# A change to a kernel

A Trainium2 kernel in raw Bass. Each change is traced through the code before it is run; then its result is given, and at the end why.

## The inputs

From the reference program:

~~~python
D_MODEL = 1024
BATCH = 1
SEQ = 1024
DEPTH = 2
N_A = DEPTH // 2
N_B = DEPTH - N_A
RET_HEADS = 4
RET_QK_DIM = D_MODEL // RET_HEADS
RET_V_DIM = 2 * D_MODEL // RET_HEADS
RET_CHUNK = 128
ROPE_BASE = 10000.0
RET_IN_WIDTH = 2 * RET_HEADS * RET_QK_DIM + 2 * RET_HEADS * RET_V_DIM
FOX_HEADS = 16
FOX_HEAD_DIM = D_MODEL // FOX_HEADS
Q_BLOCK = 128
FORGET_BIAS_CENTER = 2.0
D_FF = 4 * D_MODEL
EPS = 1e-6
MAX_POS_OFFSET = 4096
kernel_name = "yoco_retention_forgetting_attention_adaln"
_drawn_inputs = setup_inputs
def setup_inputs(seed: int = 0) -> dict:
    key = jax.random.key(seed)
    ks = jax.random.split(key, 24)
    f32 = jnp.float32
    D = D_MODEL
    def w(k, shape, fan_in, s=1.0):
        return jax.random.normal(k, shape, f32) * (s * fan_in ** -0.5)
    def gain(k, shape):
        return 1.0 + 0.02 * jax.random.normal(k, shape, f32)
    x = jax.random.normal(ks[0], (BATCH, SEQ, D), f32)
    c = jax.random.normal(ks[1], (BATCH, D), f32)
    offset = jax.random.randint(ks[2], (BATCH, 1), 0, MAX_POS_OFFSET, dtype=jnp.int32)
    positions = offset + jnp.arange(SEQ, dtype=jnp.int32)[None, :]
    return {
        "x": x,
        "c": c,
        "positions": positions,
        "norm_mix_gain": gain(ks[3], (DEPTH, D)),
        "norm_mlp_gain": gain(ks[4], (DEPTH, D)),
        "w_ada": w(ks[5], (DEPTH, D, 6 * D), D, 0.5),
        "b_ada": 0.02 * jax.random.normal(ks[6], (DEPTH, 6 * D), f32),
        "w_mlp_in": w(ks[7], (DEPTH, D, D_FF), D),
        "w_mlp_out": w(ks[8], (DEPTH, D_FF, D), D_FF),
        "ret_w_in": w(ks[9], (N_A, D, RET_IN_WIDTH), D),
        "ret_norm_gain": gain(ks[10], (N_A, RET_HEADS, RET_V_DIM)),
        "ret_w_out": w(ks[11], (N_A, RET_HEADS * RET_V_DIM, D), RET_HEADS * RET_V_DIM),
        "kv_norm_gain": gain(ks[12], (D,)),
        "kv_w_ada": w(ks[13], (D, 2 * D), D, 0.5),
        "kv_b_ada": 0.02 * jax.random.normal(ks[14], (2 * D,), f32),
        "kv_w": w(ks[15], (D, 2 * D + FOX_HEADS), D),
        "forget_bias": FORGET_BIAS_CENTER + 0.1 * jax.random.normal(ks[16], (FOX_HEADS,), f32),
        "k_norm_gain": gain(ks[17], (FOX_HEAD_DIM,)),
        "fox_w_in": w(ks[18], (N_B, D, 2 * D), D),
        "q_norm_gain": gain(ks[19], (N_B, FOX_HEAD_DIM)),
        "fox_w_out": w(ks[20], (N_B, D, D), D),
    }
def setup_inputs(seed=0):
    import zlib
    import numpy as np
    out = dict(_drawn_inputs(seed))
    spreads = {}
    factors = {'norm_mix_gain': 7.494,
     'norm_mlp_gain': 4.746,
     'ret_norm_gain': 8.0,
     'kv_norm_gain': 31.413,
     'kv_b_ada': 8.0,
     'forget_bias': 8.0,
     'k_norm_gain': 32.922,
     'q_norm_gain': 32.906}
    for name, (base, spread) in spreads.items():
        noise = np.random.default_rng([zlib.crc32(name.encode()), seed]).standard_normal(out[name].shape)
        drawn = base * np.exp(spread * noise) if base else spread * noise
        out[name] = __import__('jax').numpy.asarray(drawn.astype(out[name].dtype))
    for name, factor in factors.items():
        out[name] = (out[name] * factor).astype(out[name].dtype)
    return out
~~~

## The kernel

This version passes the check below. Parts that the changes do not touch are left out, as marked.

~~~python
from contextlib import ExitStack
import numpy as np
import concourse.bass as bass
from concourse import mybir
ALU = mybir.AluOpType
ACT = mybir.ActivationFunctionType
AX = mybir.AxisListType
F32 = mybir.dt.float32
F32R = mybir.dt.float32r
BF16 = mybir.dt.bfloat16
I32 = mybir.dt.int32
P = 128
D = 1024
S = 1024
KT = D // P
HALF = 512
RET_HEADS = 4
RET_DK = D // RET_HEADS
RET_DV = 2 * D // RET_HEADS
# ... lines 20 to 24 left out
W_QK, W_V = 0, 8
# ... lines 26 to 31 left out
A_QK, A_V, A_MLP0 = 8, 24, 56
# ... lines 33 to 36 left out
Z_RET, Z_MLP0, Z_FOX, Z_MLP1 = 0, 32, 36, 52
ZR_MLP1 = 36
# ... lines 39 to 44 stand in the diff
    def add(self, ins):
        ins.then_inc(self.sem, 1)
# ... lines 47 to 50 left out
    def loop(self, i, per, ahead=0):
        self.start, self.per = self.n, per
        self.run = i * per + ahead * per
# ... lines 54 to 57 left out
def build(nc, x, vec_a, vec_b, forget_bias, positions, w_ada, kv_w_ada, w_mlp_in, w_mlp_out, ret_w_in,
          ret_w_out, kv_w, fox_w_in, fox_w_out, ret_decay, out):
    with ExitStack() as ctx:
        def sem(name):
            return ctx.enter_context(nc.semaphore(name))
        def sb(name, shape, dt=F32):
            return ctx.enter_context(nc.sbuf_tensor(name, shape, dt))
        def region(nbytes, *layouts):
            base, sets = nc.sbuf_base, []
            for layout in layouts:
                with ExitStack() as scope:
                    sets.append([scope.enter_context(nc.sbuf_tensor(n, s, d)) for n, s, d in layout])
# ... lines 70 to 101 left out
        (misc,), (sq_high,), (q1_first, k1_first) = region(
            20 * 1024, [("misc", [P, 5, S], F32)], [("sq_high", [P, 2, S], F32R)], [("q1_first", [P, S], F32R), ("k1_first", [P, S], F32R)])
# ... lines 104 to 111 left out
        ada = sb("ada", [P, 112])
        bias_a = sb("bias_a", [P, 112])
        vec = sb("vec", [P, 67])
        c_act = sb("c_act", [P, KT])
        lane_sum = sb("lane_sum", [P, P])
        ada_lanes = sb("ada_lanes", [P, 32])
        mod = sb("mod", [P, 5, KT])
# ... lines 119 to 128 left out
        wf_raw = low_tiles[:, 1, 2 * P:3 * P].rearrange("p (k n) -> p k n", n=FOX_HEADS)
        relu_out = low_tiles[:]
# ... lines 131 to 137 stand in the diff
        slabs = (slab_h[:], slab_m, slab_s, slab_t[:])
        y_ret = misc[:, 0:2, :].rearrange("p a (b n) -> p (a b) n", n=HALF)
        y_sq = misc[:, 2, :].rearrange("p (b n) -> p b n", n=HALF)
        z_ret = misc[:, 3, :].rearrange("p (b n) -> p b n", n=HALF)
        rstd_ret = misc[:, 4, 0:HALF]
        y_acc = misc[:, 4, HALF:S]
        probs = misc[:, 0:4, :].rearrange("p a (b n) -> p (a b) n", n=HALF)
        y_fox = misc[:, 4, :]
        fv_first = stage[:, 4, :].rearrange("p (b n) -> p b n", n=P)
        qk_hi = misc[:, 3:5, :].bitcast(F32R)
# ... lines 148 to 151 left out
        f_hi_row, f_lo_row, plus_row = (misc[0:FOX_HEADS, n, :] for n in (1, 0, 2))
# ... lines 153 to 157 left out
        ada_ps, ada_ps_v, ada_ps_g = bank[6], bank[0], bank[3]
# ... lines 159 to 168 left out
        def h_temp(b, pos):
# ... lines 170 to 174 left out
            return misc[:, 2 + pos % 4 // 2, half(pos % 2)]
# ... lines 176 to 185 left out
        x_s = scratch("x_s", (KT, P, S))
        gate_k_s, gate_q_s = scratch("gate_k_s", (FOX_HEADS, 6, S)), scratch("gate_q_s", (FOX_HEADS, 4, S))
        const_ready, mean_ready = sem("const_ready"), sem("mean_ready")
        small_loaded, pos_loaded = sem("small_loaded"), sem("pos_loaded")
        stage_dma = [sem(f"stage_dma{i}") for i in range(8)]
        w_loaded = [sem(f"w_loaded{i}") for i in range(2)]
# ... lines 192 to 198 stand in the diff
        d_full, d_free = sem("d_full"), sem("d_free")
        sq_ready, sq_used, stat_full = sem("sq_ready"), sem("sq_used"), sem("stat_full")
        var_ready, rstd_done = sem("var_ready"), sem("rstd_done")
        xn_ready, h_hi_done, h_lo_done = sem("xn_ready"), sem("h_hi_done"), sem("h_lo_done")
        dve_step = sem("dve_step")
        vec_ps, vec_sb, mod_done = sem("vec_ps"), sem("vec_sb"), sem("mod_done")
        ada_acc_done, ada_ps_done, ada_read = sem("ada_acc_done"), sem("ada_ps_done"), sem("ada_read")
        ada_turned = sem("ada_turned")
        angle_ready, c_trig_done = sem("angle_ready"), sem("c_trig_done")
        rot_done = sem("rot_done")
# ... lines 209 to 298 left out
        V_ORDER, FV_ORDER = (0, 1, 2, 3, 4, 5, 6, 7), (2, 3, 4, 5, 6, 7, 0, 1)
# ... lines 300 to 304 left out
        FIRST_SRC = (1, 2, 4, 1, 2, 4)
        ring_of, pieces_of, holder, src_of, src_holder = [], [], {}, [], {}
        for b, kh in enumerate(SLABS):
            for i in range(7):
                mine = []
                for part in range(kh // 2):
# ... lines 311 to 314 left out
                    src = FIRST_SRC[e] if e < len(FIRST_SRC) else e % 4
# ... lines 316 to 323 left out
        for n, (b, i) in enumerate(P_OF):
# ... lines 325 to 327 left out
            for m in range(4):
                for at in ADDS[i]:
                    before = tile_adds.get((at, m), 0)
                    n_add += 1
                    adds_of.setdefault((n, m), []).append((at, before, n_add))
                    tile_adds[at, m] = n_add
        N_MID, N_ADD = n_mid, n_add
        def ring_a(t, slot):
            if slot == RING_X:
                return xa_hi[:] if t is w_hi else xa_lo[:]
            return t[:, slot // 2, slot % 2 * S:slot % 2 * S + S]
        def ring_b(t, slot):
            if slot == RING_X:
                return xb_hi[:] if t is z_hi else xb_lo[:]
# ... lines 342 to 344 left out
        A11, A12, A21, A22, S1 = range(5)
        PROD_A = (A11, A12, A11, S1, A21, A12, A22)
# ... lines 347 to 352 stand in the diff
            return 7 * (PAIRS_BEFORE[ph] + q) + n
        def copied(ph, q, n):
# ... lines 355 to 359 left out
        def quarter(hf, kh):
            return (slice(None), slice(4 * kh, 4 * kh + 4), half(hf))
        def raw_part(q, m, first, count):
            return w_raw[:, q % 2, :].rearrange("p (k u n) -> p u k n", u=2, n=P)[:, m, first:first + count, :]
        def split_part(t, first, count, n=HALF):
            flat = t[:].rearrange("p a n -> p (a n)")[:, first * HALF:(first + count) * HALF]
            return flat.rearrange("p (k n) -> p k n", n=n)
        def sum_rows(first, count):
            return xT[:, 4 + first:4 + first + count, half(1)]
        def gate_sum_rows(first, count):
            return misc[:, 3:5, :].rearrange("p a (b n) -> p (a b) n", n=HALF)[:, first:first + count, :]
        def in_batch(q, b, rows=sum_rows):
            raw = (lambda: raw_part(q, 0, 0, 8), lambda: rows(0, 2), lambda: rows(2, 2),
                   lambda: raw_part(q, 1, 4, 4))[b]()
            first, count, n = ((0, 2, P), (2, 2, HALF), (4, 2, HALF), (6, 1, P))[b]
# ... lines 375 to 429 left out
        def _(sp):
# ... lines 431 to 433 left out
            def load_pair(p, slot, src, first=False):
                if not first:
                    sp.wait_ge(lo_done, p - 1)
                dst = w_raw[:, slot, :].rearrange("p (k m) -> p k m", k=src.shape[1])
                sp.dma_start(dst, src).then_inc(w_loaded[slot], 16)
            def in_pair(w, col):
                return in_w(w)[:, :, bass.ds(col, 256)]
            def out_pair(w, row, j):
                rows = w[bass.ds(row, 512), :].rearrange("(k p) n -> p k n", p=P)
# ... lines 443 to 455 stand in the diff
                        col = w * D + g * 256
                        sp.dma_start(slabs[g][:, w, 4 * x:4 * x + 4, :], in_w(w_ada[0])[:, 4 * x:4 * x + 4, col:col + 256])\
                          .then_inc(slab_loaded[g][x if g < 3 else 0], 16)
            sp.wait_ge(stage_dma[4], 16)
            sp.wait_ge(mean_ready, 1)
            load_pair(0, 0, in_pair(ret_w_in, 0), first=True)
# ... lines 462 to 466 left out
            sp.wait_ge(a_full, 7)
# ... lines 468 to 494 stand in the diff
                else:
                    sp.wait_ge(split_lo_done, in_split(0, q - 2, 3))
                dst = w_raw[:, q % 2, :].rearrange("p (k m) -> p k m", k=KT)
# ... lines 498 to 518 stand in the diff
                sp.dma_start(xT[quarter(n // 2, n % 2)], x_quarter(n // 2, n % 2)).then_inc(x_moved[n], 16)
            with sp.Fori(1, RET_HEADS) as h:
                for j in range(2):
                    load_pair(h * 2 + (W_RET + j), j, out_pair(ret_w_out, h * 512, j))
            def mlp_loads(base, layer, d_end):
                for j in range(2):
                    load_pair(base + j, j, in_pair(w_mlp_in[layer], 256 * j))
# ... lines 526 to 528 left out
                def load_in(q):
# ... lines 530 to 533 left out
                    dst = w_raw[:, q % 2, :].rearrange("p (k m) -> p k m", k=KT)
                    sp.dma_start(dst, in_pair(w_mlp_in[layer], 512 + 256 * q)).then_inc(in_loaded[q % 2], 16)
# ... lines 536 to 546 left out
                def load_a(b, n, parts=(0, 1)):
                    kh, mh, kp = SLABS[b], n // 2, n % 2
                    row, each = (0, 16)[b] * P, kh // 2
                    src = w_mlp_out[layer][row:row + 2 * kh * P, mh * HALF:mh * HALF + HALF]
                    src = src.rearrange("(k two p) n -> two p k n", two=2, p=P)[kp]
                    for x in parts:
                        dst = blk_a[n][:, x * each * HALF:(x + 1) * each * HALF].rearrange("p (k n) -> p k n", n=HALF)
                        sp.dma_start(dst, src[:, x * each:x * each + each, :]).then_inc(blk_a_loaded[n][x], 16)
# ... lines 555 to 601 left out
            for g in range(2):
                for j in range(2):
                    load_pair(g * 2 + (W_FOX + j), j, out_pair(fox_w_out, g * 512, j))
                for h in range(9) if g == 0 else range(9, FOX_HEADS):
                    if h == 0:
                        sp.wait_ge(h_part_free, 1)
                        for dst, src in head_parts(1)[:4]:
                            sp.dma_start(dst, src).then_inc(second_qk_loaded, 16)
# ... lines 610 to 619 left out
        def _(pool):
# ... lines 621 to 626 left out
            for m in (ident, ident_b):
                if m is ident_b:
                    for t in range(3, 8):
                        pool.dma_start(xin[t], x[t * P:(t + 1) * P, :]).then_inc(stage_dma[t], 16)
                    pool.dma_start(misc[:, 4, :].bitcast(I32), positions.partition_broadcast(P)).then_inc(pos_loaded, 16)
# ... lines 632 to 641 left out
            def spill_v(dst, unit, a_base, order):
                for n in range(4):
                    slot = T_SLOT + n % 2
                    wait_run(a_free, unit * 8 + (a_base + 2 * n + 2))
                    rows = dst[order[2 * n] * P:(order[2 * n] + 2) * P, bass.ds(unit * HALF, HALF)]
# ... lines 647 to 649 left out
            def sum_squares(a):
                for hf in range(2):
                    squares_before, sums_before = 16 * a - 8 + 8 * hf, 13 * (a - 1) + 7 * hf
                    for k in range(1, 8 - hf):
# ... lines 654 to 656 left out
                        before = squared[:, 0, half(hf)] if k == 1 else rstd[:, half(hf)]
# ... lines 658 to 665 left out
            pool.wait_ge(rot_done, 8)
            def load_decay(h, in_tile, q_tile, done):
                dec = ret_decay[bass.ds(h, 1)]
                for dst, src in ((in_tile[:, 0:P], dec[:, :, 0:P].rearrange("a p n -> p (a n)")),
                                 (in_tile[:, P:388], dec[:, :, 0:260].rearrange("a p n -> p (a n)")),
                                 (q_tile, dec[:, 0:1, 0:260].rearrange("a b n -> (a b n)").partition_broadcast(P))):
                    pool.dma_start(dst, src).then_inc(done, 16)
# ... lines 673 to 682 left out
            for dst, src, n in ((rk_first[:], qk_s[8:10, :, 0:HALF].rearrange("a p n -> p a n"), 3),
# ... lines 684 to 686 left out
                pool.dma_start(dst, src).then_inc(ret_first_loaded, 16)
            spill_gates(NG - 1)
            pool.wait_ge(in_full, full(0, NG, 0))
            def load_head(h):
                def tokens(src, first, hf):
                    return src[bass.ds(first, 2), :, hf * HALF:(hf + 1) * HALF].rearrange("a p n -> p a n")
                for hf in range(2):
# ... lines 694 to 698 left out
                    rows = v_s[cols, bass.ds(h * RET_DV, RET_DV)].rearrange("(b p) n -> p b n", p=P)
                    pool.dma_start(rv[:, 4 * hf:4 * hf + 4, :], rows).then_inc(ret_loaded[hf], 16)
# ... lines 701 to 704 left out
            for dst, src in ((rq[:, :, upper], qk_s[0:2, :, upper].rearrange("a p n -> p a n")),
                             (rk[:, :, upper], qk_s[8:10, :, upper].rearrange("a p n -> p a n")),
                             (rv[:, 4:8, :], v_s[upper, 0:RET_DV].rearrange("(b p) n -> p b n", p=P))):
                pool.dma_start(dst, src).then_inc(ret_second_loaded, 16)
# ... lines 709 to 716 left out
            def mlp(layer):
                def load_b(e):
                    n = prod_of[e]
                    b, i = P_OF[n]
                    src, before, _ = src_of[e]
                    first = (0, 8)[b] + 2 * pieces_of[n].index(e)
                    if before is not None:
                        pool.wait_ge(ring_b_lo, layer * NE + before + 1)
                    pool.dma_start(misc[:, src, :].rearrange("p (k n) -> p k n", n=HALF),
                                 t_s[i, first:first + 2].rearrange("k p n -> p k n")).then_inc(piece_b_loaded[src], 16)
# ... lines 727 to 770 left out
            def load_qk(h, done, first=0):
                for dst, src in head_parts(h)[first:]:
                    pool.dma_start(dst, src).then_inc(done, 16)
            def load_v(h):
# ... lines 775 to 777 left out
                pool.dma_start(dst[:, :, at:at + 64], rows).then_inc(done, 16)
# ... lines 779 to 817 left out
        def _(act):
            def log_and_exp():
                nc.scalar.preload_act_table_set("natural_log_exp_and_others")
            def prep(p, slot, first=False):
                act.wait_ge(w_loaded[slot], (p // 2) * 16 + 16 if isinstance(p, int) else p * 8 + (16 - 8 * slot))
# ... lines 823 to 831 left out
            def root(n, src, dst, scale):
                act.wait_ge(stat_full, n)
                nc.scalar.activation(dst, src, ACT.Ln, scale=scale, bias=EPS).then_inc(var_ready, 1)
# ... lines 835 to 838 left out
            def h_high(b, pos):
                hf, k = h_item(b, pos)
                act.wait_ge(xn_ready, 16 * b + pos + 1)
                nc.scalar.activation(h_hi[:, k, half(hf)], h_temp(b, pos), ACT.Identity,
                                     bias=ada[:, H_SHIFT[b] + k:H_SHIFT[b] + k + 1]).then_inc(h_hi_done, 1)
# ... lines 844 to 942 left out
            def gate_high(q, b):
# ... lines 944 to 954 left out
                nc.scalar.activation(hi, raw, ACT.Copy).then_inc(split_hi_done, 1)
# ... lines 956 to 1064 left out
            def mlp(layer, w_base, a_base, ready_base, z_base):
# ... lines 1066 to 1069 left out
                def t_high(i):
                    raw, hi, _ = t_tiles(i)
# ... lines 1072 to 1076 left out
                    nc.scalar.activation(hi, raw, ACT.Copy).then_inc(split_hi_done, 1)
                def in_high(q, b):
                    raw, hi, _ = in_batch(q, b)
# ... lines 1080 to 1087 left out
                    nc.scalar.activation(hi, raw, ACT.Copy).then_inc(split_hi_done, 1)
# ... lines 1089 to 1103 left out
                def high(e):
# ... lines 1105 to 1108 left out
                    slot, before = ring_of[e]
                    if before is not None:
                        wait_piece_free(act, layer, before)
# ... lines 1112 to 1123 left out
                    src, _, nth = src_of[e]
                    act.wait_ge(piece_b_loaded[src], 16 * (layer * SRC_LOADS[src] + nth))
                    nc.scalar.activation(ring_b(z_hi, slot), misc[:, src, :], ACT.Copy).then_inc(ring_b_hi, 1)
# ... lines 1127 to 1243 left out
            nc.scalar.activation(f_hi_row.bitcast(F32R), misc[0:FOX_HEADS, 0, :], ACT.Copy).then_inc(f_log_hi, 1)
# ... lines 1245 to 1291 left out
        def _(dve):
            step = Tally(dve_step)
            TT, TS, STT = nc.vector.tensor_tensor, nc.vector.tensor_scalar, nc.vector.scalar_tensor_tensor
            def chain(ins):
                step.add(ins)
                dve.wait_ge(dve_step, step.now())
            def prep(p, slot):
                dve.wait_ge(hi_done, p + 1)
# ... lines 1300 to 1311 stand in the diff
                if k == KT - 1:
# ... lines 1313 to 1326 stand in the diff
                    in1=vec[:, gain_at:gain_at + KT], op0=ALU.add, op1=ALU.mult).then_inc(mod_done, 1)
                dve.wait_ge(mod_done, b + 4)
# ... lines 1329 to 1334 left out
            def h_low(b, pos):
                hf, k = h_item(b, pos)
                dve.wait_ge(h_hi_done, 16 * b + pos + 1)
                STT(out=h_lo[:, k, half(hf)], in0=h_temp(b, pos), scalar=ada[:, H_SHIFT[b] + k:H_SHIFT[b] + k + 1],
                    in1=h_hi[:, k, half(hf)].bitcast(F32), op0=ALU.add, op1=ALU.subtract).then_inc(h_lo_done, 1)
            def normed(b, first, last):
                for pos in range(first, last):
# ... lines 1342 to 1358 left out
            nc.vector.tensor_copy(lane_sum[:, 32:P].rearrange("p (a n) -> p a n", n=32),
                                  diagonal.unsqueeze(1).broadcast_to([P, 3, 32])).then_inc(ada_turned, 1)
            dve.wait_ge(vec_ps, 2)
            nc.vector.tensor_copy(bias_a[:], bank[7][:, 0:112]).then_inc(vec_sb, 1)
# ... lines 1363 to 1375 left out
            def part(g, x):
                if g < 3:
                    dve.wait_ge(slab_loaded[g][x], 32)
                else:
                    dve.wait_ge(slab_loaded[g][0], 64)
                for k in range(4 * x, 4 * x + 4):
                    raw = slabs[g][:, :, k, :]
# ... lines 1383 to 1387 left out
                    ins = STT(out=ada_part, in0=raw, scalar=c_act[:, k:k + 1], in1=ada_part, op0=ALU.mult, op1=ALU.add)
                    if k + 1 < KT:
                        chain(ins)
                    else:
                        ins.then_inc(part_done, 1)
            def first_columns(g):
# ... lines 1394 to 1396 left out
                ins = TT(both(ada), mod_ps(g)[:, 0:4].rearrange("p (w k) -> p w k", k=2), both(bias_a), ALU.add)
                if g < 3:
                    chain(ins)
                else:
                    ins.then_inc(ada_read, 2)
                    dve.wait_ge(ada_read, 2)
# ... lines 1403 to 1430 left out
            prep(W_QK + 1, 1)
# ... lines 1432 to 1439 left out
            chain(nc.vector.tensor_copy(posf, misc[:, 4, :].bitcast(I32)))
# ... lines 1441 to 1444 left out
                chain(STT(out=angle, in0=posf, scalar=-c, in1=angle, op0=ALU.mult, op1=ALU.add))
# ... lines 1446 to 1457 stand in the diff
                chain(TT(t2, x2, sinT[:], ALU.mult))
# ... lines 1459 to 1461 left out
                TT(x2, x2, t1, ALU.add).then_inc(rot_done, 1)
# ... lines 1463 to 1482 stand in the diff
                    if j % 2 == 0:
# ... lines 1484 to 1497 stand in the diff
                plus = ((1, 0), (1, 1), (1, 1), (0, 1))[i]
                minus = (quarter(0, 0), quarter(0, 0), quarter(1, 0), quarter(1, 1))[i]
# ... lines 1500 to 1510 left out
            def gate_t_low(i):
                raw, hi, lo = gate_t_tiles(i)
                dve.wait_ge(split_hi_done, t_split(0, i))
                TT(lo, raw, hi.bitcast(F32), ALU.subtract).then_inc(split_lo_done, 1)
# ... lines 1515 to 1526 left out
            def gate_low(q, b):
                raw, hi, lo = in_batch(q, b, gate_sum_rows)
                dve.wait_ge(split_hi_done, in_split(0, q, b))
                TT(lo, raw, hi.bitcast(F32), ALU.subtract).then_inc(split_lo_done, 1)
            def gate_add(q, n):
# ... lines 1532 to 1534 left out
                if n < 2:
                    dve.wait_ge(stage_dma[T_SLOT + 1 - n], T_G + 16 * q)
# ... lines 1537 to 1558 stand in the diff
            gate_t_low(2)
# ... lines 1560 to 1566 stand in the diff
            for q in range(NG):
                chunk = 10 + q // 2
                if q:
                    gate_low(q, 3)
                if q + 1 < NG:
# ... lines 1572 to 1578 stand in the diff
                    gate_low(q + 1, 1)
                for n in range(3):
                    gate_add(q, n)
                if q + 1 < NG:
                    gate_low(q + 1, 2)
# ... lines 1584 to 1590 stand in the diff
                STT(out=x_half, in0=bank[ring[q % 4]], scalar=ada[:, gate + q % 8:gate + q % 8 + 1],
                    in1=x_half, op0=ALU.mult, op1=ALU.add).then_inc(d_free, 1)
# ... lines 1593 to 1626 left out
            dve.wait_ge(ada_read, 14)
            def ret_head(h, add, first=False):
# ... lines 1629 to 1669 left out
                def add_squares(hf, v):
# ... lines 1671 to 1673 left out
                    before = y_sq[:, 0, :] if v == 1 else y_acc
                    TT(y_acc, before, y_sq[:, v % 2, :], ALU.add).then_inc(ysq_added, 1)
# ... lines 1676 to 1725 left out
            def mlp(layer, w_base, a_base, z_base, ready_base, gate):
                def square(s, j, out):
                    dve.wait_ge(a_free, s * 4 + (a_base + j + 1))
                    src = relu_out[:, j % 2, :]
                    if len(out.shape) == 3:
                        src = src.rearrange("p (b n) -> p b n", n=HALF)
                    TT(out, src, src, ALU.mult).then_inc(z_ready, 1)
# ... lines 1733 to 1743 left out
                def token_sums(i):
# ... lines 1745 to 1751 left out
                    for k in range(4) if i else ():
                        if i == 2:
                            t3 = xT[:, k, half(1)]
                            dve.wait_ge(in_sum_done, t_summed(layer + 1, 1))
                            ins = STT(out=t3, in0=xT[:, 4 + k, half(1)], scalar=shift_diff[:, k:k + 1], in1=t3,
                                      op0=ALU.add, op1=ALU.subtract)
                        elif i == 1:
                            t2 = xT[:, 4 + k, half(1)]
                            dve.wait_ge(in_sum_done, t_summed(layer + 1, 2 + k))
                            ins = STT(out=t2, in0=t2, scalar=ada[:, at + 4 + k:at + 5 + k], in1=xT[:, k, half(0)],
                                      op0=ALU.add, op1=ALU.subtract)
                        else:
                            t4 = xT[:, 4 + k, half(0)]
                            dve.wait_ge(in_sum_done, t_summed(layer + 1, 6 + k))
                            ins = STT(out=t4, in0=t4, scalar=ada[:, at + 4 + k:at + 5 + k], in1=xT[:, 4 + k, half(1)],
                                      op0=ALU.add, op1=ALU.subtract)
                        ins.then_inc(in_sum_done, 1)
                def t_low(i):
                    raw, hi, lo = t_tiles(i)
                    dve.wait_ge(split_hi_done, t_split(layer + 1, i, FIRST_HI))
                    TT(lo, raw, hi.bitcast(F32), ALU.subtract).then_inc(split_lo_done, 1)
# ... lines 1773 to 1783 left out
                def in_low(q, b):
                    raw, hi, lo = in_batch(q, b)
                    dve.wait_ge(split_hi_done, in_split(layer + 1, q, b, FIRST_HI))
                    TT(lo, raw, hi.bitcast(F32), ALU.subtract).then_inc(split_lo_done, 1)
# ... lines 1788 to 1803 left out
                def relu_square(out, src):
                    STT(out=out, in0=src, scalar=0.0, in1=src, op0=ALU.max, op1=ALU.mult).then_inc(c_squared, 1)
# ... lines 1806 to 1839 left out
                def add_product(n):
# ... lines 1841 to 1843 left out
                    for m in range(4):
                        dve.wait_ge(o_full, layer * 4 * NP + 4 * n + m + 1)
                        for (mh, th), before, _ in adds_of[n, m]:
                            if before:
                                dve.wait_ge(o_read, layer * N_ADD + before)
# ... lines 1849 to 2083 left out
        def _(pe):
            MM = nc.tensor.matmul
            mean_of_all = mean_all[:, 0:1].broadcast_to([P, P])
            def split_product(outs, hi, lo, b_hi, b_lo, k, last_k, begin, end, first_k=0):
                first, last = k == first_k, k == last_k
# ... lines 2089 to 2100 left out
            def in_unit(p, slot, u, a_job, a_par):
                if u == 0:
                    pe.wait_ge(lo_done, p + 1)
                pe.wait_ge(a_free, a_job - 1)
                outs = (bank[2 * a_par], bank[2 * a_par + 1])
                for k in range(KT):
                    split_product(outs, in_part(w_hi, slot, u, k), in_part(w_lo, slot, u, k), h_hi, h_lo, k,
                                  KT - 1, w_begun if (u == 0 and k == 0) else None, a_full)
# ... lines 2109 to 2143 left out
                m.then_inc(stat_full, 1)
            def sums_after(a):
# ... lines 2146 to 2155 stand in the diff
            nc.tensor.transpose(bank[7][:, 0:112], rows_a, ident[0:112, 0:112]).then_inc(vec_ps, 1)
            nc.tensor.transpose(bank[7][:, 128:195], rows_b, ident[0:67, 0:67]).then_inc(vec_ps, 1)
            def x_turn(t):
# ... lines 2159 to 2163 left out
                for f in range(KT):
# ... lines 2165 to 2230 left out
            def v_unit(i, w_base, a_base, order, between=None, upper_free=None):
                for slot in range(2):
                    pe.wait_ge(lo_done, i * 2 + (w_base + slot + 1))
                    for n, t in enumerate(order):
                        if slot == 0 and n in (0, 2):
                            pe.wait_ge(a_free, i * 8 + (a_base - (n == 0)))
                        if slot == 0 and t == 4 and upper_free:
                            pe.wait_ge(*upper_free)
                        tokens = slice(t * P, (t + 1) * P)
                        for k in range(4):
                            kt, cols = slot * 4 + k, slice(k * HALF, (k + 1) * HALF)
                            m = MM(bank[t], h_hi[:, kt, tokens], w_hi[:, slot, cols], start=kt == 0, stop=False)
                            if n == 0 and k == 0:
                                m.then_inc(w_begun, 1)
                            MM(bank[t], h_hi[:, kt, tokens], w_lo[:, slot, cols], start=False, stop=False)
                            m = MM(bank[t], h_lo[:, kt, tokens], w_hi[:, slot, cols], start=False, stop=kt == KT - 1)
                        if slot == 1:
                            m.then_inc(a_full, 1)
                        if slot == 1 and t == 5 and between:
                            pe.wait_ge(a_free, i * 8 + (a_base + 1))
                            between()
# ... lines 2252 to 2275 left out
            def in_body(i, w_base, a_base, after=None, b=None, between=None, half_way=None):
                if b is not None:
                    in_two_units(i * 2 + w_base, 0, i * 4 + a_base, a_base % 2, b, between or half_way)
                    for j in (2, 3):
                        in_unit(i * 2 + (w_base + 1), 1, j % 2, i * 4 + (a_base + j), (a_base + j) % 2)
                        if after and j == 2:
                            after(0)
                            after(1)
                    return
                for j in range(4):
                    in_unit(i * 2 + (w_base + j // 2), j // 2, j % 2, i * 4 + (a_base + j), (a_base + j) % 2)
                    if after and j:
                        after(j - 1)
                if after:
                    after(3)
# ... lines 2291 to 2317 left out
            first_units()
            for j in (2, 3):
# ... lines 2320 to 2338 stand in the diff
                def turn(c):
# ... lines 2340 to 2346 left out
                    for b in range(2):
                        for d in range(2):
                            tokens, at = slice((2 * c + b) * P, (2 * c + b + 1) * P), b * C + d * P
# ... lines 2350 to 2382 left out
                def inside(c):
                    pe.wait_ge(score_done, h * 4 + (c + 1))
                    if c == 0 and first:
                        pe.wait_ge(ada_read, 14)
# ... lines 2387 to 2408 left out
                    pe.wait_ge(ysq_added, h * 6 + (3 * hf + 3))
                    MM(bank[7 if hf else 4], mean_of_all, y_acc, start=True, stop=True).then_inc(yvar_full, 1)
# ... lines 2411 to 2417 stand in the diff
                turn(1)
# ... lines 2419 to 2443 left out
            def mlp(layer, w_base, a_base, d_base, z_base, b, between, after):
                def product(n):
                    i, at = P_OF[n][1], (n + 1) % 2 * 4
                    for e in pieces_of[n]:
# ... lines 2448 to 2450 left out
                        for k in range(2):
                            first = e == pieces_of[n][0] and k == 0
                            last = e == pieces_of[n][-1] and k == 1
# ... lines 2454 to 2643 left out
def kernel(x, c, positions, norm_mix_gain, norm_mlp_gain, w_ada, b_ada, w_mlp_in, w_mlp_out, ret_w_in,
# ... lines 2645 to 2651 left out
    ahead = np.arange(S)[None, :] - np.arange(P)[:, None]
# ... lines 2653 to 2676 left out
~~~

## The check

Each version is built for the chip and then run in the instruction-level simulator with its race detector on. The run must end, and the outputs must be finite and agree with the reference within bounds. A version can fail by a data race, a semaphore race, a deadlock, NaN or inf, wrong values, a read of memory that it has not written, or a refusal by the build. The simulator fills memory that was never written with NaN and refuses most reads of bytes that still belong to an earlier tile.

## Change 1, to the kernel above

~~~diff
--- before.py
+++ after.py
@@ -39,6 +39,7 @@
 E_QK, E_V, E_FK, E_FV, E_FQ, E_OG = 16, 80, 80, 112, 112, 144
 T_V, T_G, T_FK, T_FV, T_FQ = 16, 144, 272, 272, 336
 ADA0, ADA1, ADAKV = 0, 48, 96
+ADA_GROUPS = ((2,), (3,), (4,), (5,), (6,), (7,), (8,), (9,), (10,), (11,), (12,), (13,))
 class Tally:
     def __init__(self, sem):
         self.sem, self.n, self.run = sem, 0, 0
@@ -131,7 +132,7 @@
         t_stage = misc[:, 0:4, :].rearrange("p a (b n) -> p (a b) n", n=HALF)
         p_copy = low_tiles[:].rearrange("p a (b n) -> p (a b) n", n=HALF)
         c22_kept = misc[:, 4, 0:HALF]
-        ada_raw = misc[:, 0:2, :]
+        ada_ring = [misc[:, at, :] for at in (0, 1, 3, 4)]
         ada_acc = misc[:, 2, :]
         ada_part = low_tiles[:, 1, HALF:S].rearrange("p (a n) -> p a n", n=2 * P)
         slab_m, slab_s = (t[:, 0:4, :].rearrange("p (w a) (b n) -> p w (a b) n", w=2, n=2 * P) for t in (misc, stage))
@@ -192,7 +193,7 @@
         slab_loaded = [[sem(f"slab_loaded{g}_{x}") for x in range(2)] for g in range(3)] + [[sem("slab_loaded3")]]
         part_done, columns_full = sem("part_done"), sem("columns_full")
         x_evacuated, h_made = sem("x_evacuated"), sem("h_made")
-        ada_loaded = [sem(f"ada_loaded{i}") for i in range(2)]
+        ada_loaded = [sem(f"ada_loaded{i}") for i in range(2)] + slab_loaded[0]
         hi_done, lo_done = sem("hi_done"), sem("lo_done")
         w_begun = sem("w_begun")
         a_full, a_free = sem("a_full"), sem("a_free")
@@ -347,6 +348,13 @@
         SUMS = ((S1, A21, A22, ALU.add), (A21, A11, A21, ALU.subtract), (A11, S1, A11, ALU.subtract),
                 (A12, A12, A11, ALU.subtract))
         SUM_OF = {3: 0, 4: 1, 2: 2, 5: 3}
+        ADA_WIDE = 64
+        ada_slot, ada_held, ada_count = [], [], []
+        for n in range(96):
+            slot = n % (4 if n < ADA_WIDE else 2)
+            ada_held.append(max((e for e in range(n) if ada_slot[e] == slot), default=None))
+            ada_count.append(16 * ada_slot.count(slot) + (16 if slot < 2 else 48))
+            ada_slot.append(slot)
         NQ = 14
         PAIRS_BEFORE, T_SUMS = (0, 8, 22), (10, 13, 13)
         def full(ph, q, n):
@@ -443,13 +451,18 @@
                 return rows[:, :, j * 512:(j + 1) * 512]
             def half_pair(w, j, col):
                 return w[j * 512:(j + 1) * 512, bass.ds(col, 512)].rearrange("(k p) n -> p k n", p=P)
-            def ada_load(chunk, k, w, col):
-                if isinstance(chunk, int) and chunk == 2 and k < 2:
+            def ada_load(chunk, k):
+                n = (chunk - 2) * 8 + k
+                if ada_held[n] is None:
                     sp.wait_ge(columns_full, 4)
                 else:
-                    sp.wait_ge(ada_acc_done, chunk * 8 + (k - 17))
-                sp.dma_start(ada_raw[:, k % 2, :], w[k * P:(k + 1) * P, bass.ds(col, 1024)])\
-                  .then_inc(ada_loaded[k % 2], 16)
+                    sp.wait_ge(ada_acc_done, ada_held[n] + 1)
+                w = kv_w_ada if chunk >= 12 else w_ada[chunk // 6]
+                col = chunk % 6 * 1024
+                sp.dma_start(ada_ring[ada_slot[n]], w[k * P:(k + 1) * P, col:col + 1024]).then_inc(ada_loaded[ada_slot[n]], 16)
+            def ada_loads(chunk, first, last):
+                for k in range(first, last):
+                    ada_load(chunk, k)
             def load_slab(g):
                 for x in range(2):
                     for w in range(2):
@@ -468,27 +481,25 @@
             sp.wait_ge(sq_ready, 7)
             load_pair(1, 1, in_pair(ret_w_in, 256), first=True)
             load_slab(3)
-            def body(p, srcs, chunk, w_a, col_a, ahead=False):
-                if ahead:
-                    for j in range(2):
-                        load_pair(p + (2 + j), j, srcs[j])
-                for j in range(2):
-                    if not ahead:
-                        load_pair(p + (2 + j), j, srcs[j])
-                    for k in range(4 * j, 4 * j + 4):
-                        ada_load(chunk, k, w_a, col_a)
-            body(W_QK, [in_pair(ret_w_in, 512 + 256 * j) for j in range(2)], 2, w_ada[0], 2048, True)
-            with sp.Fori(1, 3) as i:
-                body(i * 2 + W_QK, [in_pair(ret_w_in, i * 512 + 512 + 256 * j) for j in range(2)],
-                     i + 2, w_ada[0], i * 1024 + 2048)
+            def key_pair(p):
+                load_pair(p, p % 2, in_pair(ret_w_in, 256 * p))
+            def value_pair(p):
+                load_pair(p, p % 2, half_pair(ret_w_in, p % 2, 2048 + (p - W_V) // 2 * 512))
             def x_quarter(hf, kh):
                 return x_s[4 * kh:4 * kh + 4, :, half(hf)].rearrange("k p n -> p k n")
-            body(W_V - 2, [half_pair(ret_w_in, j, 2048) for j in range(2)], 5, w_ada[0], 5120)
+            key_pair(2)
+            key_pair(3)
+            for i in range(4):
+                for j in range(2):
+                    if i:
+                        (key_pair if i < 3 else value_pair)(2 * i + 2 + j)
+                    ada_loads(2 + i, 4 * j, 4 * j + 4)
             for n in range(4):
                 sp.dma_start(x_quarter(n // 2, n % 2), xT[quarter(n // 2, n % 2)]).then_inc(x_moved[n], 16)
-            with sp.Fori(0, 3) as i:
-                body(i * 2 + W_V, [half_pair(ret_w_in, j, i * 512 + 2560) for j in range(2)],
-                     i + 6, w_ada[1], i * 1024)
+            for i in range(3):
+                for j in range(2):
+                    value_pair(W_V + 2 * i + 2 + j)
+                    ada_loads(6 + i, 4 * j, 4 * j + 4)
             def load_gate(q):
                 if q < 2:
                     sp.wait_ge(lo_done, W_V + 7 + q)
@@ -498,21 +509,16 @@
                 sp.dma_start(dst, in_pair(ret_w_in, 4096 + 256 * q)).then_inc(in_loaded[q % 2], 16)
             for j in range(2):
                 load_gate(j)
-                for k in range(4 * j, 4 * j + 4):
-                    ada_load(9, k, w_ada[1], 3072)
+                ada_loads(9, 4 * j, 4 * j + 4)
             for q in range(NG):
-                w_a, col_a = ((w_ada[1], 4096), (w_ada[1], 5120), (kv_w_ada, 0), (kv_w_ada, 1024))[q // 2]
-                k0 = 4 * (q % 2)
-                for k in range(k0, k0 + 2):
-                    ada_load(10 + q // 2, k, w_a, col_a)
+                ada_loads(10 + q // 2, q % 2 * 4, q % 2 * 4 + 2)
                 if q + 2 < NG:
                     load_gate(q + 2)
                 else:
                     j = q + 2 - NG
                     sp.wait_ge(split_lo_done, in_split(0, q, 3))
                     load_pair(W_RET + j, j, out_pair(ret_w_out, 0, j), first=True)
-                for k in range(k0 + 2, k0 + 4):
-                    ada_load(10 + q // 2, k, w_a, col_a)
+                ada_loads(10 + q // 2, q % 2 * 4 + 2, q % 2 * 4 + 4)
             sp.wait_ge(c_added, added(0, NG - 1, 3))
             sp.wait_ge(ret_second_loaded, 48)
             for n in range(4):
@@ -1300,12 +1306,14 @@
                 TT(w_lo[:, slot, :], w_raw[:, slot, :], w_hi[:, slot, :].bitcast(F32), ALU.subtract)\
                     .then_inc(lo_done, 1)
             def ada_tile(chunk, k):
-                dve.wait_ge(ada_loaded[k % 2], (chunk - 2) * 64 + (16 * (k // 2) + 16))
-                raw = ada_raw[:, k % 2, :]
+                n = (chunk - 2) * 8 + k
+                dve.wait_ge(ada_loaded[ada_slot[n]], ada_count[n])
+                raw = ada_ring[ada_slot[n]]
                 if k == 0:
+                    dve.wait_ge(ada_turned, chunk - 1)
                     ins = TS(ada_acc, raw, c_act[:, 0:1], None, ALU.mult)
                 else:
-                    dve.wait_ge(ada_acc_done, chunk * 8 + (k - 16))
+                    dve.wait_ge(ada_acc_done, n)
                     ins = STT(out=ada_acc, in0=raw, scalar=c_act[:, k:k + 1], in1=ada_acc,
                               op0=ALU.mult, op1=ALU.add)
                 ins.then_inc(ada_acc_done, 1)
@@ -1313,14 +1321,18 @@
                     ada_turn(chunk)
             def ada_turn(chunk):
                 dve.wait_ge(ada_acc_done, chunk * 8 - 8)
-                nc.vector.tensor_reduce(ada_lanes[:], ada_acc.rearrange("p (b n) -> p b n", n=32), AX.X, ALU.add,
-                                        apply_transpose=True).then_inc(ada_turned, 1)
-            def ada_lane_columns(chunk, src=ada_ps):
-                dve.wait_ge(ada_ps_done, chunk - 1)
-                cols = bass.ds(chunk * 8, 8)
+                at = [group.index(chunk) for group in ADA_GROUPS if chunk in group][0]
+                nc.vector.tensor_reduce(ada_lanes[:, 32 * at:32 * at + 32], ada_acc.rearrange("p (b n) -> p b n", n=32),
+                                        AX.X, ALU.add, apply_transpose=True).then_inc(ada_turned, 1)
+            def ada_tiles(chunk, first, last):
+                for k in range(first, last):
+                    ada_tile(chunk, k)
+            def ada_lane_columns(g, src=ada_ps):
+                dve.wait_ge(ada_ps_done, g + 1)
+                cols = slice(ADA_GROUPS[g][0] * 8, ADA_GROUPS[g][-1] * 8 + 8)
                 for a in range(4):
                     rows = slice(32 * a, 32 * a + 32)
-                    ins = TT(ada[rows, cols], src[rows, a:32:4], bias_a[rows, cols], ALU.add)
+                    ins = TT(ada[rows, cols], src[rows, a:32 * len(ADA_GROUPS[g]):4], bias_a[rows, cols], ALU.add)
                 ins.then_inc(ada_read, 1)
             def modulation(b, scale_at, gain_at):
                 STT(out=mod[:, b, :], in0=ada[:, scale_at:scale_at + KT], scalar=1.0,
@@ -1446,12 +1458,11 @@
             TS(sinT[:], angle, PI, -PI, ALU.min, ALU.max).then_inc(angle_ready, 1)
             dve.wait_ge(angle_ready, 1)
             STT(out=cosT[:], in0=sinT[:], scalar=-1.0, in1=sinT[:], op0=ALU.mult, op1=ALU.max).then_inc(angle_ready, 1)
-            def ada_tiles(chunk, j):
-                for k in ((0, 1, 2), (3, 4, 5), (6, 7), ())[j]:
-                    ada_tile(chunk, k)
             dve.wait_ge(c_trig_done, 3)
             def rotary(unit, j):
                 dve.wait_ge(a_free, unit + (A_QK + j + 2))
+                if unit + j:
+                    dve.wait_ge(rot_done, (unit + j) // 2)
                 x1, x2 = stage[:, j, :], stage[:, j + 1, :]
                 t1, t2 = stage[:, T_SLOT, :], stage[:, T_SLOT + 1, :]
                 step.add(TT(t1, x1, sinT[:], ALU.mult))
@@ -1463,20 +1474,16 @@
             def first_trip():
                 prep(W_QK + 2, 0)
                 rotary(0, 0)
-                for k in range(3):
-                    ada_tile(2, k)
+                ada_tiles(2, 0, 3)
                 rotary(0, 2)
             def second_trip():
                 prep(W_QK + 3, 1)
-                for k in range(3, KT):
-                    ada_tile(2, k)
+                ada_tiles(2, 3, 8)
                 rotary(4, 0)
                 prep(W_QK + 4, 0)
-                for k in range(4):
-                    ada_tile(3, k)
-                ada_lane_columns(2)
-                for k in range(4, KT):
-                    ada_tile(3, k)
+                ada_tiles(3, 0, 4)
+                ada_lane_columns(0)
+                ada_tiles(3, 4, 8)
                 rotary(4, 2)
             def qk_trip(i, before=None):
                 for j in range(4):
@@ -1484,14 +1491,14 @@
                         prep(i * 2 + (W_QK + j // 2 + 1), (j // 2 + 1) % 2)
                     if before and j == 1:
                         before()
-                    ada_tiles(i + 2, j)
+                    ada_tiles(i + 2, *((0, 3), (3, 6), (6, 8), (8, 8))[j])
                     if j == 3:
-                        ada_lane_columns(i + 2)
+                        ada_lane_columns(i)
                     if j % 2:
                         rotary(i * 4, j - 1)
             first_trip()
             second_trip()
-            qk_trip(2, before=lambda: ada_lane_columns(3))
+            qk_trip(2, before=lambda: ada_lane_columns(1))
             qk_trip(3)
             def gate_t_sums(i):
                 out = xT[(quarter(0, 0), quarter(1, 1), quarter(1, 0), quarter(0, 1))[i]]
@@ -1537,22 +1544,21 @@
                 TT(g_tiles[:, row, :], gate_banks(q)[at], g_kept[kept], ALU.add).then_inc(c_added, 1)
             def v_trip(i):
                 prep(i * 2 + (W_V + 1), 1)
-                for k in range(KT):
-                    ada_tile(i + 6, k)
+                ada_tiles(i + 6, 0, 8)
                 if i < 3:
                     prep(i * 2 + (W_V + 2), 0)
             v_trip(0)
             for n in range(4):
                 dve.wait_ge(x_moved[n], 16)
             gate_t_sums(0)
-            ada_lane_columns(6, ada_ps_v)
+            ada_lane_columns(4, ada_ps_v)
             v_trip(1)
             gate_t_sums(2)
-            ada_lane_columns(7, ada_ps_v)
+            ada_lane_columns(5, ada_ps_v)
             v_trip(2)
             gate_t_sums(1)
             gate_t_sums(3)
-            ada_lane_columns(8, ada_ps_v)
+            ada_lane_columns(6, ada_ps_v)
             gate_t_low(0)
             v_trip(3)
             gate_sums(0)
@@ -1560,7 +1566,7 @@
             gate_t_low(1)
             gate_low(0, 0)
             gate_low(0, 1)
-            ada_lane_columns(9, ada_ps_v)
+            ada_lane_columns(7, ada_ps_v)
             gate_low(0, 2)
             gate_t_low(3)
             gate_low(0, 3)
@@ -1572,7 +1578,7 @@
                     gate_sums(q + 1)
                     gate_low(q + 1, 0)
                 if q and q % 2 == 0:
-                    ada_lane_columns(chunk - 1, ada_ps_g)
+                    ada_lane_columns(chunk - 3, ada_ps_g)
                 for k in range(4 * (q % 2), 4 * (q % 2) + 2):
                     ada_tile(chunk, k)
                 if q + 1 < NG:
@@ -1584,7 +1590,7 @@
                 for k in range(4 * (q % 2) + 2, 4 * (q % 2) + 4):
                     ada_tile(chunk, k)
             prep(W_RET, 0)
-            ada_lane_columns(13, ada_ps_g)
+            ada_lane_columns(11, ada_ps_g)
             def add_job(d_job, q, gate, ring):
                 dve.wait_ge(d_full, d_job + (q + 1))
                 x_half = xT[:, q % 8, half(q // 8)]
@@ -2146,10 +2152,11 @@
                 return lambda hf, n: norm_sums(a, 0) if (hf, n) == (1, 1) else None
             def sums_between(a):
                 return lambda hf, k: norm_sums(a, 1) if (hf, k) == (0, 3) else None
-            def ada_sums(chunk, ada_ps=ada_ps):
-                pe.wait_ge(ada_turned, chunk)
-                pe.wait_ge(ada_read, chunk)
-                MM(ada_ps[:, 0:32], lane_sum[:], ada_lanes[:], start=True, stop=True,
+            def ada_sums(g, ada_ps=ada_ps):
+                width = 32 * len(ADA_GROUPS[g])
+                pe.wait_ge(ada_turned, ADA_GROUPS[g][-1])
+                pe.wait_ge(ada_read, g + 2)
+                MM(ada_ps[:, 0:width], lane_sum[:], ada_lanes[:, 0:width], start=True, stop=True,
                    skip_group_check=True).then_inc(ada_ps_done, 1)
             pe.wait_ge(const_ready, 4)
             pe.wait_ge(small_loaded, 48)
@@ -2320,19 +2327,19 @@
                 in_unit(W_QK + 1, 1, j % 2, A_QK + j, (A_QK + j) % 2)
             in_two_units(W_QK + 2, 0, A_QK + 4, A_QK % 2, 0)
             in_unit(W_QK + 3, 1, 0, A_QK + 6, A_QK % 2)
+            ada_sums(0)
+            in_unit(W_QK + 3, 1, 1, A_QK + 7, (A_QK + 1) % 2)
+            in_body(2, W_QK, A_QK, b=0, half_way=lambda hf, k: ada_sums(1) if (hf, k) == (0, KT - 1) else None)
             ada_sums(2)
-            in_unit(W_QK + 3, 1, 1, A_QK + 7, (A_QK + 1) % 2)
-            in_body(2, W_QK, A_QK, b=0, half_way=lambda hf, k: ada_sums(3) if (hf, k) == (0, KT - 1) else None)
-            ada_sums(4)
             in_body(3, W_QK, A_QK, b=0)
-            ada_sums(5)
-            with pe.Fori(0, 4) as i:
+            ada_sums(3)
+            for i in range(4):
                 pe.wait_ge(ada_read, i + 6)
-                v_unit(i, W_V, A_V, V_ORDER, lambda: ada_sums(i + 6, ada_ps=ada_ps_v))
+                v_unit(i, W_V, A_V, V_ORDER, lambda: ada_sums(i + 4, ada_ps=ada_ps_v))
             pe.wait_ge(ada_read, 10)
             for q in range(NG):
                 in_products(0, q, ((A_V + 25, A_V + 26, A_V + 27), (A_MLP0, 0, 0)), gate_t_tiles, gate_banks,
-                            (lambda: ada_sums(9 + q // 2, ada_ps=ada_ps_g)) if q and q % 2 == 0 else None)
+                            (lambda: ada_sums(7 + q // 2, ada_ps=ada_ps_g)) if q and q % 2 == 0 else None)
             def ret_head(h, after=None, first=False):
                 def of(c):
                     return (rq_first, rk_first, rv_first) if first and c < 2 else (rq, rk, rv)
@@ -2411,7 +2418,7 @@
                 turn(0)
                 score(0)
                 if first:
-                    ada_sums(13, ada_ps=ada_ps_g)
+                    ada_sums(11, ada_ps=ada_ps_g)
                 state(0)
                 score(1)
                 inside(0)
~~~

### Trace

1. Hunks in order.
- `ADA_GROUPS`: twelve groups of one chunk each, chunks 2 to 13.
- `ada_raw` (misc rows 0 and 1) becomes `ada_ring`, misc rows 0, 1, 3, 4.
- `ada_loaded` gains `slab_loaded[0][0]` and `slab_loaded[0][1]`.
- Tables `ada_slot`, `ada_held`, `ada_count` are added, with four slots for n < 64 and two after.
- SP: `ada_load` is rewritten, and the `Fori` bodies become Python loops over `key_pair`, `value_pair` and `ada_loads`.
- DVE: `ada_tile`, `ada_turn` and `ada_lane_columns` are reindexed. A wait on `ada_turned` and a wait on `rot_done` are added, and the trips are renumbered.
- PE: `ada_sums` is indexed by group, and the V `Fori` is unrolled.

2. Load counts.
- Slot 0 gets n=0, 4, 8, ... with `ada_count[0]` = 16 and `ada_count[4]` = 32.
- Slot 2 starts at 48. `load_slab(0)` puts two DMAs on each `slab_loaded[0][x]`, one for each w, which is 32, and 32+16 = 48.
- Middle trip: n=30 is slot 2 with seven earlier entries (2, 6, ..., 26), so the count is 112+48 = 160 = 32+8*16.
- n=63 is slot 3 and n=64 is slot 0 held by 60. From there slots alternate 0 and 1, and n=95 is slot 1 held by 93.
- Could the old wait `slab_loaded[0][x] >= 32` be met by a new increment? The first new load waits `columns_full >= 4`, which lies downstream of group 0's `part`. The sharing is sound.

3. Release of a slot between ring uses. Load n=4 waits `ada_acc_done >= ada_held[4]+1` = 1, and tile 0 increments to 1. Load n=64 waits 61, the increment of tile 60. Each tile waits `ada_acc_done >= n`, equal to the old `chunk*8 + k - 16`. Reuse within the ring is ordered.

4. Weight pairs.
- i=1 loads p=4, 5 at columns 1024 and 1280. The old form gave 512+512+256j, the same.
- i=2 gives p=6, 7 at 1536 and 1792.
- i=3 gives `value_pair(8)` and `value_pair(9)` at 2048.
- The V loop gives p=10, 11 at 2560, up to p=14, 15 at 3584. All match.
- Chunk 5 has column 5120, chunk 6 has `w_ada[1]` column 0, chunk 12 has `kv_w_ada` column 0, chunk 13 has column 1024. All match.

5. Group indices.
- `ada_sums(0)` waits `ada_turned >= 2` (1 from the initial copy, 1 from chunk 2's turn) and `ada_read >= 2`, as before.
- `ada_lane_columns(0)` waits `ada_ps_done >= 1` and writes columns 16:24.
- V trips use i+4 for chunk i+6. The gate uses 7+q//2 on PE and chunk-3 on DVE, and the last is 11 for chunk 13, `ada_ps_done >= 12`. The width is 32 everywhere and `at` is 0, so `ada_lanes` stays inside its 32 columns.
- Does a turn overwrite lanes that PE still reads? Chunk 3's turn comes after `ada_lane_columns(0)`, which waited for PE. In `qk_trip(2)` the `before` call at j=1 precedes tiles 6 and 7.

6. New DVE waits. `ada_turned >= chunk-1` at k=0 is 1 for chunk 2, already given by the `lane_sum` copy, and 2 for chunk 3, given by chunk 2's turn. `rot_done >= (unit+j)//2` is 1 for `rotary(0, 2)` and 2 for `rotary(4, 0)`. These are satisfied by earlier calls, so neither hangs.

7. New ring rows against other users of misc. Row 4 is written early by Pool: `pool.dma_start(misc[:, 4, :].bitcast(I32), positions.partition_broadcast(P)).then_inc(pos_loaded, 16)`. It is read on DVE by `chain(nc.vector.tensor_copy(posf, misc[:, 4, :].bitcast(I32)))`, after `prep(W_QK + 1, 1)`. The first load into row 4 is n=3, because `ada_ring[3]` is `misc[:, 4, :]`. Is it held until the copy has read the positions?

8. SP before n=3:
- `load_slab(3)` comes first.
- `key_pair(2)` waits `lo_done >= 1` and `key_pair(3)` waits `lo_done >= 2`.
- Then come n=0, 1, 2, 3. `ada_held` is None for all four, so each waits only `columns_full >= 4`.

`lo_done` = 2 is the increment of the subtract inside `prep(W_QK + 1, 1)`, which stands ahead of the positions copy. `columns_full` is the PE side of the slab column sums. Its group-3 input comes from `part`, and `first_columns(3)` belongs to the start-up modulation. Those call lines are left out, but nothing printed ties that count to `posf`. A later DVE event such as `ada_acc_done`, `angle_ready` or `rot_done` would prove the read complete, and SP waits on none before n=3.

9. Does anything else order them? SP does not wait `pos_loaded` in the printed path, and having the positions loaded would not prove them read anyway. DMAs from SP and Pool share engines but, by the Trainium skill's DMA page, two DMAs are ordered only by a completion semaphore. So the weight rows may land in row 4 before or during the int32 copy. In the old code rows 0 and 1 alone were loaded, so row 4 was free for positions. The finding is an unordered write and read of misc row 4, 4096 bytes per partition.

10. Remaining places. Row 3 was in `slab_m`, whose reads end before `columns_full` 4. Where `angle` and `posf` lie is left out. At the far end, rows 3 and 4 serve `gate_sum_rows`. `gate_sums(0)` on DVE follows `v_trip(3)`, which consumes n=56 to 63, and from n=64 only rows 0 and 1 are used. This end closes through `ADA_WIDE = 64` and the wait `ada_acc_done >= 64` in `ada_turn(9)`, with which `v_trip(3)` ends.

11. Weighing. Counts, columns and group indices agree, and no cyclic wait appears. The one fault is load n=3 against the positions copy, met early in the run and independent of the data. If the copy happens to run first in time, the values stay right, but the missing order remains for the race detector. The forecast is a data race on misc row 4. The residual doubt is an unseen wait in the omitted DVE or PE start-up lines.

Verdict before the run: it fails with a data race (chance of passing: 13 in 100).

### Result

The version failed with a data race.

~~~text
RaceCondition: Single-core race (core 0)
WRITE(misc) without proper synchronization with prior op READ(misc) which is DVE instruction #72, but this WRITE is only synchronized with DVE instructions through #71. The current op is SDMA packets on HWDGE queue of SP (qSPDynamicHW) engines 0,1,2,3,4,5,6,7,8,9,10,11,12,13,14,15 (#26 on engine 0).
Prior Instruction I-5358 : DVE TensorCopy wait:S[pos_loaded]>=16 out=[dt.float32@stage_set+4096:[[6144, 128], [1, 1024]]] in=[dt.int32@misc_set+4096:[[5120, 128], [1, 1024]]]  update:S[dve_step]++1
Current Instruction I-90 :  SP DMACopy wait:S[columns_full]>=4 out=[dt.float32@misc_set+4096:[[5120, 128], [1, 1024]]] in=[dt.float32@w_ada_set+2361344:[[6144, 128], [1, 1024]]] queue=qSPDynamicHW mode=Copy oob_is_err=True cce_op=AluOpType.bypass single_packet=False ant_dge_precooked=True  update:S[slab_loaded0_1]+=16
~~~

## Trying a fix

Steps 7 to 9 already found this fault. `I-90` is load n=3 into row 4, and `I-5358` is the positions copy, DVE instruction #72. The `lo_done` wait of `key_pair(3)`, ahead of the load on SP, most likely reaches only #71, in `prep(W_QK + 1, 1)`. SP must wait for an event after the copy.

~~~diff
--- before.py
+++ after.py
@@ -455,4 +455,6 @@
                 n = (chunk - 2) * 8 + k
                 if ada_held[n] is None:
+                    if ada_slot[n] == 2:
+                        sp.wait_ge(angle_ready, 1)
                     sp.wait_ge(columns_full, 4)
                 else:
~~~

The first `angle_ready` increment follows the positions copy, which `chain` has completed on DVE. Waiting before n=2 orders both new rows after it, and n=3 follows on SP. Pairs 2 and 3 and loads 0 and 1 are issued earlier, and the angle work should need no later load, so a cycle is unlikely. Slot counts do not change. The main risk is an unseen user of row 3 or 4, or a second race that the first one hid. Chance of passing: 83 in 100.

The patched version passed the check.

The run confirms that the missing order was the only fault this check met; the patched version was not run on a chip. The patch cures the fault but adds more order than the message asks. `if ada_slot[n] == 2:` also holds load n=2, into row 3, for which no run showed a need, and so gives up its possible overlap with the angle work. Testing for slot 3 there would spare it.

## Why change 1 failed

The rule, from the message, is that a DMA write over bytes that an instruction of another engine has read needs a wait, direct or through other waits, proving that read complete. In the kernel that passed first, `ada_raw` was `misc[:, 0:2, :]`, so no weight row landed in row 4.

A chip has the same hole. The DMA page gives only the completion semaphore as ordering, and no wait orders this load after the DVE read, so weights could replace positions and spoil the rotary angles. The copy stands behind the subtract on DVE, and nothing makes it finish reading before the rows land; this was not run on a chip.

The trace in hindsight. The forecast before the first run was right, and steps 7 to 9 decided it. One sentence of step 3 is too wide: `ada_acc_done >= n` is waited on only by tiles with k above 0, while a k = 0 tile waits `ada_turned >= chunk-1`, as step 6 says. That does not touch the finding.

Step 8 rested on left-out lines for `columns_full` and for SP lines between the slab loads. The message settles that doubt with the DVE instruction that the write is synchronized through. Step 10 left the place of `posf` open; the message puts it in `stage_set`, outside misc. Step 10's claim that `slab_m` reads end before `columns_full` 4 also rested on unseen lines. The patched version does not test it alone, since its first load into row 3 waits for `angle_ready` as well. The trace named no second fault, and the run showed none.

To carry over. When a load ring is widened into rows of a shared buffer, list for each new row its last earlier use, a read or a write, and check that the ring's first load into that row is ordered, directly or through other waits, after that use, since a wait that guards the old rows may stop short of it.
